# A change to a kernel

A Trainium2 kernel in Tile. Each change is traced through the code before it is run; then its result is given, and at the end why.

## The reference

~~~python
import jax, jax.numpy as jnp
from jax import lax
import numpy as np
D_MODEL = 1024
BATCH = 1
SEQ = 2048
DEPTH = 2
N_A_LAYERS = DEPTH // 2
N_B_LAYERS = DEPTH - N_A_LAYERS
CHUNK = 128
A_EXPAND = 2
A_WIDTH = A_EXPAND * D_MODEL
A_GROUPS = 16
A_GROUP_DIM = A_WIDTH // A_GROUPS
HEAD_DIM = 64
N_Q_HEADS = D_MODEL // HEAD_DIM
N_KV_HEADS = max(1, N_Q_HEADS // 8)
Q_PER_KV = N_Q_HEADS // N_KV_HEADS
B_WIDTH = N_Q_HEADS * HEAD_DIM
KV_WIDTH = N_KV_HEADS * HEAD_DIM
WINDOW = 128
ROPE_THETA = 10000.0
EPS = 1e-5
kernel_name = "yoco_gmlp_swa_sink_hybrid"
def rms_norm(x, g):
    xf = x.astype(jnp.float32)
    y = xf * lax.rsqrt(jnp.mean(xf * xf, axis=-1, keepdims=True) + EPS) * g.astype(jnp.float32)
    return y.astype(x.dtype)
def layer_norm(x, g, b):
    xf = x.astype(jnp.float32)
    mu = jnp.mean(xf, axis=-1, keepdims=True)
    xc = xf - mu
    var = jnp.mean(xc * xc, axis=-1, keepdims=True)
    y = xc * lax.rsqrt(var + EPS) * g.astype(jnp.float32) + b.astype(jnp.float32)
    return y.astype(x.dtype)
def rotary(x, pos):
    dh = x.shape[-1]
    inv_freq = ROPE_THETA ** (-jnp.arange(0, dh, 2, dtype=jnp.float32) / dh)
    ang = pos[:, None] * inv_freq[None, :]
    cos = jnp.cos(ang)[None, :, None, :].astype(x.dtype)
    sin = jnp.sin(ang)[None, :, None, :].astype(x.dtype)
    x1, x2 = jnp.split(x, 2, axis=-1)
    return jnp.concatenate([x1 * cos - x2 * sin, x2 * cos + x1 * sin], axis=-1)
def band(t):
    b, s, h, d = t.shape
    blk = t.reshape(b, s // CHUNK, CHUNK, h, d)
    prev = jnp.concatenate([jnp.zeros_like(blk[:, :1]), blk[:, :-1]], axis=1)
    return jnp.concatenate([prev, blk], axis=2)
def gmlp_mixer(h, w_in, ln_g, ln_b, ws, bs, w_out):
    b, s, _ = h.shape
    nc = s // CHUNK
    z = h @ w_in
    u, v, g = jnp.split(z, 3, axis=-1)
    v = layer_norm(v, ln_g, ln_b)
    v = v.reshape(b, nc, CHUNK, A_GROUPS, A_GROUP_DIM)
    causal = jnp.tril(jnp.ones((CHUNK, CHUNK), dtype=bool))
    wsm = jnp.where(causal[None], ws, jnp.zeros_like(ws)).astype(v.dtype)
    sv = jnp.einsum('gts,bcsgd->bctgd', wsm, v) + bs.T[:, :, None].astype(v.dtype)
    sv = sv.reshape(b, s, A_WIDTH)
    y = u * sv * jax.nn.silu(g)
    return y @ w_out
def swa_mixer(h, k_band, v_band, pos, w_in, b_q, sinks, w_out):
    b, s, _ = h.shape
    nb = s // CHUNK
    z = h @ w_in
    q, g = jnp.split(z, 2, axis=-1)
    q = (q + b_q).reshape(b, s, N_Q_HEADS, HEAD_DIM)
    q = rotary(q, pos).reshape(b, nb, CHUNK, N_KV_HEADS, Q_PER_KV, HEAD_DIM)
    scores = jnp.einsum('bnqhrd,bnkhd->bnhrqk', q, k_band).astype(jnp.float32) * (HEAD_DIM ** -0.5)
    qi = jnp.arange(CHUNK)[:, None]
    kj = jnp.arange(2 * CHUNK)[None, :]
    rel = kj - CHUNK - qi
    in_window = (rel <= 0) & (rel > -WINDOW)
    key_valid = (jnp.arange(nb)[:, None] * CHUNK + jnp.arange(2 * CHUNK)[None, :] - CHUNK) >= 0
    mask = in_window[None] & key_valid[:, None, :]
    scores = jnp.where(mask[None, :, None, None], scores, -jnp.inf)
    sink = sinks.astype(jnp.float32).reshape(N_KV_HEADS, Q_PER_KV)[None, None, :, :, None, None]
    m = jnp.maximum(jnp.max(scores, axis=-1, keepdims=True), sink)
    p = jnp.exp(scores - m)
    denom = jnp.sum(p, axis=-1, keepdims=True) + jnp.exp(sink - m)
    p = (p / denom).astype(v_band.dtype)
    o = jnp.einsum('bnhrqk,bnkhd->bnqhrd', p, v_band).reshape(b, s, B_WIDTH)
    y = o * jax.nn.silu(g)
    return y @ w_out
def setup_inputs(seed: int = 0) -> dict:
    key = jax.random.key(seed)
    ks = jax.random.split(key, 20)
    f32 = jnp.float32
    nrm = lambda k, shp, sc: jax.random.normal(k, shp, f32) * sc
    return {
        "x": nrm(ks[0], (BATCH, SEQ, D_MODEL), 1.0),
        "a_norm_g": 1.0 + nrm(ks[1], (N_A_LAYERS, D_MODEL), 0.02),
        "a_w_in": nrm(ks[2], (N_A_LAYERS, D_MODEL, 3 * A_WIDTH), D_MODEL ** -0.5),
        "a_ln_g": 1.0 + nrm(ks[3], (N_A_LAYERS, A_WIDTH), 0.02),
        "a_ln_b": nrm(ks[4], (N_A_LAYERS, A_WIDTH), 0.02),
        "a_ws": nrm(ks[5], (N_A_LAYERS, A_GROUPS, CHUNK, CHUNK), 0.5 * CHUNK ** -0.5),
        "a_bs": 1.0 + nrm(ks[6], (N_A_LAYERS, A_GROUPS, CHUNK), 0.02),
        "a_w_out": nrm(ks[7], (N_A_LAYERS, A_WIDTH, D_MODEL), 0.5 * A_WIDTH ** -0.5),
        "kv_norm_g": 1.0 + nrm(ks[8], (D_MODEL,), 0.02),
        "w_kv": nrm(ks[9], (D_MODEL, 2 * KV_WIDTH), D_MODEL ** -0.5),
        "b_kv": nrm(ks[10], (2 * KV_WIDTH,), 0.02),
        "b_norm_g": 1.0 + nrm(ks[11], (N_B_LAYERS, D_MODEL), 0.02),
        "b_w_in": nrm(ks[12], (N_B_LAYERS, D_MODEL, 2 * B_WIDTH), D_MODEL ** -0.5),
        "b_bq": nrm(ks[13], (N_B_LAYERS, B_WIDTH), 0.02),
        "b_sinks": nrm(ks[14], (N_B_LAYERS, N_Q_HEADS), 1.0),
        "b_w_out": nrm(ks[15], (N_B_LAYERS, B_WIDTH, D_MODEL), B_WIDTH ** -0.5),
        "final_norm_g": 1.0 + nrm(ks[16], (D_MODEL,), 0.02),
    }
def reference(x, a_norm_g, a_w_in, a_ln_g, a_ln_b, a_ws, a_bs, a_w_out, kv_norm_g, w_kv, b_kv,
              b_norm_g, b_w_in, b_bq, b_sinks, b_w_out, final_norm_g):
    b, s, _ = x.shape
    pos = jnp.arange(s, dtype=jnp.float32)
    h = x
    k_band = None
    v_band = None
    for l in range(DEPTH):
        if l < N_A_LAYERS:
            i = l
            h = h + gmlp_mixer(rms_norm(h, a_norm_g[i]), a_w_in[i], a_ln_g[i], a_ln_b[i],
                               a_ws[i], a_bs[i], a_w_out[i])
        else:
            if l == N_A_LAYERS:
                kv = rms_norm(h, kv_norm_g) @ w_kv + b_kv
                k, v = jnp.split(kv, 2, axis=-1)
                k = rotary(k.reshape(b, s, N_KV_HEADS, HEAD_DIM), pos)
                v = v.reshape(b, s, N_KV_HEADS, HEAD_DIM)
                k_band = band(k)
                v_band = band(v)
            i = l - N_A_LAYERS
            h = h + swa_mixer(rms_norm(h, b_norm_g[i]), k_band, v_band, pos,
                              b_w_in[i], b_bq[i], b_sinks[i], b_w_out[i])
    return rms_norm(h, final_norm_g)
_drawn_inputs = setup_inputs
def setup_inputs(seed=0):
    import zlib
    import numpy as np
    out = dict(_drawn_inputs(seed))
    spreads = {}
    factors = {'a_norm_g': 5.861,
     'a_ln_g': 8.0,
     'a_ln_b': 8.0,
     'a_bs': 8.0,
     'kv_norm_g': 8.0,
     'b_kv': 4.956,
     'b_norm_g': 8.0,
     'b_bq': 8.0,
     'b_sinks': 64.0,
     'final_norm_g': 8.179}
    for name, (base, spread) in spreads.items():
        noise = np.random.default_rng([zlib.crc32(name.encode()), seed]).standard_normal(out[name].shape)
        drawn = base * np.exp(spread * noise) if base else spread * noise
        out[name] = __import__('jax').numpy.asarray(drawn.astype(out[name].dtype))
    for name, factor in factors.items():
        out[name] = (out[name] * factor).astype(out[name].dtype)
    return out
~~~

## The kernel

This version passes the check below. Parts that the changes do not touch are left out, as marked.

~~~python
import heapq
from collections import deque
from contextlib import ExitStack
import numpy as np
import concourse.bass as bass
import concourse.tile as tile
from concourse import mybir
from concourse._compat import with_exitstack
from concourse.masks import make_identity
F32 = mybir.dt.float32
F32R = mybir.dt.float32r
I32 = mybir.dt.int32
AF = mybir.ActivationFunctionType
ALU = mybir.AluOpType
P = 128
S = 2048
D = 1024
KD = D // P
TB = 512
NB = S // TB
TT = TB // P
AW = 2048
NJ = AW // P
NQ = 4
HD = 64
RING = 6
EPS = 1e-5
SC = HD ** -0.5
NEG = -3.0e38
TH = 2
# ... lines 31 to 39 stand in the diff
RN2 = 5
TAIL1 = 3
TAIL2 = 4
TAIL_POOL = ()
GATE_ENG = 'V'
STEPS = ("11", "12", "s2", "s1", "s3", "s4", "22")
PLAIN = ("11", "12", "21", "22")
PIECES = "k00 k01 q00 q01 g00 q10 q11 g01 q20 q21 g10 q30 q31 g11 g20 g21 g30 g31".split()
ATT = [11, 12, 14, 15, 18, 20, 20, 22, 23, 26, 28, 28, 29, 31, 33, 35]
S_T = 4
# ... lines 50 to 54 left out
def trunk(ctx: ExitStack, tc: tile.TileContext, xT, wv, wug, wao, wkv, wqg, wbo, wsT, bs, gains, lngb,
          bq, bkv, sinks, rot, masks, out):
    nc = tc.nc
    V, A, G, PE = nc.vector, nc.scalar, nc.gpsimd, nc.tensor
    glob = ctx.enter_context(tc.tile_pool(name="glob", bufs=1))
    xcg = ctx.enter_context(tc.tile_pool(name="xcg", bufs=1))
    sm = ctx.enter_context(tc.tile_pool(name="sm", bufs=6))
    psum = ctx.enter_context(tc.tile_pool(name="psum", bufs=8, space=bass.MemoryType.PSUM))
    dram = ctx.enter_context(tc.tile_pool(name="dram", bufs=1, space=bass.MemoryType.DRAM))
    hD = [[dram.tile([P, TB], F32, name=f"h{b}_{k}", tag=f"h{b}_{k}") for k in range(KD)] for b in range(NB)]
    rD = [dram.tile([P, TB], F32, name=f"r{b}", tag=f"r{b}") for b in range(NB)]
    pD = [[dram.tile([P, TB], F32, name=f"p{b}_{k}", tag=f"p{b}_{k}") for k in range(KD)] for b in range(NB)]
# ... lines 67 to 74 stand in the diff
    gen = [None]
    def load(dst, src):
        nc.sync.dma_start(dst, src)
    def slot(dt=F32):
        return gen[0].tile([P, TB], dt, name="s", tag="s")
    def bank():
        return psum.tile([P, 512], F32, name="ps", tag="ps")
    ident = glob.tile([P, P], F32, name="ident")
    make_identity(nc, ident)
    ident_r = glob.tile([P, P], F32R, name="ident_r")
# ... lines 85 to 96 left out
    A.activation(warm, neghalf, AF.Square)
    g_sb = glob.tile([P, 4, KD], F32, name="g_sb")
    nc.sync.dma_start(g_sb, gains)
    a_g, kv_g, b_g, f_g = (g_sb[:, i, :] for i in range(4))
    def split(hi, lo, src, lo_eng=None):
        A.copy(hi, src)
        (lo_eng or V).tensor_tensor(lo, src, hi.bitcast(F32), ALU.subtract)
    def mm3(ps, ah, al, bh, bl, first, last):
        PE.matmul(ps, ah, bh, start=first, stop=False)
        PE.matmul(ps, ah, bl, start=False, stop=False)
        PE.matmul(ps, al, bh, start=False, stop=last)
# ... lines 108 to 111 left out
    now = [0]
    events = []
    def at(when, fn):
        heapq.heappush(events, (when, len(seq), fn))
        seq.append(0)
    seq = []
    def after(n, fn):
        at(now[0] + n, fn)
    def half():
# ... lines 121 to 138 stand in the diff
            if kind == "k" and j == 0:
                order += wkvD
            elif kind == "q" and j == 0:
                order += wqgD[2 * i:2 * i + 2]
            elif kind == "g":
                order.append(wqgD[8 + 2 * i + j])
        order += [wbo[i] for i in range(8)]
    ready = deque()
    wraw = [None]
    pos = [0]
    wtag = [0]
    def fetch():
        if pos[0] >= len(order):
# ... lines 152 to 163 stand in the diff
        wh, wl = w[:, :1024], w[:, 1024:]
        if src.shape[-1] == 2048:
            G.dma_start(w, src)
        else:
            raw = wraw[0].tile([P, 1024], F32, name="w_raw", bufs=W_RAW_BUFS)
# ... lines 169 to 174 stand in the diff
                break
            fetch()
        return ready.popleft()
    def sumsq_step(acc, src, eng=G):
        sq = slot()
        A.activation(sq, src, AF.Square)
        if acc is None:
            return sq
        eng.tensor_tensor(acc, acc, sq, ALU.add)
        return acc
    def by_token(mean, n):
        dg = slot()[:, :n * P].rearrange("p (c t) -> p c t", c=n)
        idb = ident[:, None, :].broadcast_to([P, n, P])
        V.tensor_tensor(dg, mean.rearrange("p (c t) -> p c t", c=n), idb, ALU.mult)
        m4 = sm.tile([P, n], F32, name="m4")
        V.tensor_reduce(m4, dg, mybir.AxisListType.X, ALU.add)
        V.tensor_scalar(m4, m4, EPS, None, ALU.add)
        r4 = sm.tile([P, n], F32, name="r4")
        G.tensor_tensor(r4, m4, neghalf.broadcast_to([P, n]), ALU.pow)
        return r4, dg, idb
    def rnorm(acc, done, wait=RN1, wait2=RN2, on_r4=None):
        ah, al = slot(F32R), slot(F32R)
        split(ah, al, acc, G)
        def first():
            ps = bank()
            PE.matmul(ps, inv_r, ah, start=True, stop=False)
            PE.matmul(ps, inv_r, al, start=False, stop=True)
            r4, _, idb = by_token(ps, TT)
            if on_r4:
                on_r4(r4)
            parts = []
            r4h = sm.tile([P, TT], F32R, name="r4h")
            V.tensor_copy(r4h, r4)
            r4l = sm.tile([P, TT], F32, name="r4l")
            V.tensor_tensor(r4l, r4, r4h.bitcast(F32), ALU.subtract)
            for z in (r4h.bitcast(F32), r4l):
                d = slot(F32R)
                V.tensor_tensor(d.rearrange("p (c t) -> p c t", c=TT), idb,
                                z[:, :, None].broadcast_to([P, TT, P]), ALU.mult)
                parts.append(d)
            def second():
                ps2 = bank()
                PE.matmul(ps2, ones_r, parts[0], start=True, stop=False)
                PE.matmul(ps2, ones_r, parts[1], start=False, stop=True)
                r = slot()
                A.copy(r, ps2)
                done(r)
            after(wait2, second)
        after(wait, first)
    def proj(xh, xl):
        wh, wl = weights()
        ps = bank()
        for k in range(KD):
            ks = slice(k * P, (k + 1) * P)
            mm3(ps, wh[:, ks], wl[:, ks], xh[k], xl[k], k == 0, k == KD - 1)
# ... lines 230 to 233 left out
    def hn_steps(b, hh, hl):
        box = []
        def step(k):
            if not hnt:
                hnt.extend(xcg.tile([P, 4 * TB], F32R, name="hn", tag=t) for t in ("11h", "11l", "12h", "12l"))
            if not box:
                r = slot()
                nc.sync.dma_start(r, rD[b])
                box.append(r)
            raw = slot()
            nc.sync.dma_start(raw, hD[b][k])
            V.tensor_tensor(raw, raw, box[0], ALU.mult)
            ks = slice((k % 4) * TB, (k % 4 + 1) * TB)
            h, l = (hnt[2 * (k // 4) + i][:, ks] for i in range(2))
            split(h, l, raw)
            hh.append(h)
            hl.append(l)
        return [lambda k=k: step(k) for k in range(KD)]
    with ExitStack() as actx:
        xca = actx.enter_context(tc.tile_pool(name="xca", bufs=1))
        ac = actx.enter_context(tc.tile_pool(name="ac", bufs=1))
        gen[0] = actx.enter_context(tc.tile_pool(name="gena", bufs=GEN_A))
        wraw[0] = actx.enter_context(tc.tile_pool(name="wra", bufs=1))
        lngb_sb = ac.tile([P, 2, NJ], F32, name="lngb_sb")
        ln_g, ln_b = lngb_sb[:, 0, :], lngb_sb[:, 1, :]
# ... lines 259 to 294 stand in the diff
            load(w3, wsT[:, 4 * q:4 * q + 4, :])
            load(c, bs[q * 512:(q + 1) * 512].partition_broadcast(P))
            def first():
                G.affine_select(out=w3, in_=w3, pattern=[[0, 4], [1, P]], base=0, channel_multiplier=-1,
                                compare_op=ALU.is_ge, fill=0.0)
            def second():
                ps = bank()
                PE.matmul(ps, ones, w, start=True, stop=True)
                for i in range(4):
                    ts, j = slice(i * P, (i + 1) * P), 4 * q + i
                    V.scalar_tensor_tensor(c[:, ts], ps[:, ts], ln_b[:, j:j + 1], c[:, ts], ALU.mult, ALU.add)
                    G.dma_start(wscD[j][:, :P], w[:, ts])
                    G.dma_start(wscD[j][:, P:], c[:, ts])
            after(2, first)
            after(5, second)
        def stat_steps(b):
            acc = [None]
            tiles = {}
            def fetch_x(k):
                tiles[k] = slot()
                load(tiles[k], xT[b, k])
            def step(k):
                acc[0] = sumsq_step(acc[0], tiles.pop(k), V)
# ... lines 318 to 352 stand in the diff
            G.tensor_tensor(a21, a11, a21, ALU.subtract)
            put(2, a21)
            G.tensor_tensor(a11, a22, a11, ALU.subtract)
            put(1, a11)
            G.tensor_tensor(a12, a12, a11, ALU.subtract)
            put(3, a12)
        pre_jobs = [(wkv[i], wkvD[i], kv_g[:, 4 * i:4 * i + 4], 4) for i in range(2)]
        pre_jobs += [(wqg[i], wqgD[i], b_g[:, 4 * (i % 2):4 * (i % 2) + 4], 4) for i in range(8)]
        pre_jobs += [(wqg[i], wqgD[i], b_g, 8) for i in range(8, 16)]
        def prescale(i):
            src, dst, g, nk = pre_jobs[i // 2]
            nk //= 2
            z = i % 2
            w = slot()
            load(w, src[:, z * 512:(z + 1) * 512])
# ... lines 368 to 374 stand in the diff
            product(a, "11", True)
            p1 = keep(a, 11)
            on_step(0)
            c = [bank() for _ in range(width)]
            product(c, "12", True)
            done(11, c, p1)
            on_step(1)
            product(a, "s2", False)
            u2 = keep(a, 12)
            on_step(2)
            c = [bank() for _ in range(width)]
            product(c, "s1", True)
            p5 = keep(c, 22)
            on_step(3)
            product(a, "s3", False)
            done(22, a, p5)
            on_step(4)
            product(c, "s4", False)
# ... lines 393 to 397 left out
        def copies(banks, quarter):
            out = []
            for ps in banks:
                t = slot()
                A.copy(t, ps)
                out.append(t)
            return out
        def by_columns(banks, n, first):
            xh, xl = X[n]
            for ps in banks:
                wh, wl = weights()
                for k in range(4):
                    cs, ts = slice(k * P, (k + 1) * P), slice(k * TB, (k + 1) * TB)
                    mm3c(ps, wh[:, cs], wl[:, cs], xh[:, ts], xl[:, ts], first and k == 0)
                half()
        def by_tokens(banks, n, first):
            xh, xl = X[n]
            for k in range(4):
                wh, wl = weights()
                for t, ps in enumerate(banks):
                    ts = slice(k * TB + t * P, k * TB + (t + 1) * P)
                    mm3c(ps, xh[:, ts], xl[:, ts], wh, wl, first and k == 0)
                half()
        def vphase(sb):
            st = [sm.tile([P, 4, 6], F32, name="bst", bufs=16) for _ in range(2 * TT)]
            for g in range(2):
                def done(quarter, banks, old):
                    col, ch = 2 * g + quarter // 10 - 1, TT * (quarter % 10 - 1)
                    for t, ps in enumerate(banks):
                        if old:
                            v = old[t]
                            V.tensor_tensor(v, ps, v, ALU.add)
                        else:
                            v = slot()
                            A.copy(v, ps)
                        V.bn_stats(st[ch + t][:, col, :], v)
                        G.dma_start(vD[sb][col][:, ch + t, :], v)
                chain_of(TT, by_tokens, copies, done, lambda s: None)
            return moments(st)
        def vphase_first():
            st = [sm.tile([P, 4, 6], F32, name="bst", bufs=16) for _ in range(2 * TT)]
            for c in range(4):
                for h in range(2):
                    banks = [bank() for _ in range(TT)]
                    for k in range(KD):
                        wh, wl = weights()
                        for t, ps in enumerate(banks):
                            ts = slice(t * P, (t + 1) * P)
                            mm3(ps, fx[h, k][0][:, ts], fx[h, k][1][:, ts], wh, wl, k == 0, k == KD - 1)
                        half()
                    for t, ps in enumerate(banks):
                        v = slot()
                        A.activation(v, ps, AF.Copy, scale=r4[h][:, t:t + 1])
                        A.dma_start(vD[0][c][:, TT * h + t, :], v)
                        V.bn_stats(st[TT * h + t][:, c, :], v)
            return moments(st)
        def moments(st):
            mv = sm.tile([P, 2 * TT, 2], F32, name="mv8", bufs=2)
            for t in range(2 * TT):
                V.bn_aggr(mv[:, t, :], st[t])
            rs = sm.tile([P, 2 * TT], F32, name="rs8", bufs=2)
            V.tensor_scalar(rs, mv[:, :, 1], EPS, None, ALU.add)
            G.tensor_tensor(rs, rs, neghalf.broadcast_to([P, 2 * TT]), ALU.pow)
            nb = sm.tile([P, 2 * TT], F32, name="nb8", bufs=2)
            V.scalar_tensor_tensor(nb, mv[:, :, 0], -1.0, rs, ALU.mult, ALU.mult)
            return nb, rs
        def load_v(sb, j):
            v = vtile().rearrange("p (c d) -> p c d", c=2 * TT)
            load(v, vD[sb][j // 4][:, :, (j % 4) * P:(j % 4 + 1) * P])
            wc = ac.tile([P, 256], F32, name="wc", bufs=3)
            load(wc, wscD[j])
            return v, wc
        def mix(j, ln, v, wc, us, sgs):
            nb, rs = ln
            for c in range(2 * TT):
                A.activation(v[:, c, :], v[:, c, :], AF.Identity, bias=nb[:, c:c + 1], scale=rs[:, c:c + 1])
            for h in range(2):
                psm = bank()
                for t in range(TT):
                    PE.matmul(psm[:, t * P:(t + 1) * P], v[:, h * TT + t, :], wc[:, :P], start=True, stop=True)
                sv = slot()
# ... lines 479 to 485 stand in the diff
            vs = []
            def done(quarter, banks, old):
                h = quarter % 10 - 1
                for i, ps in enumerate(banks):
                    if quarter == 21:
                        t = slot()
                        A.activation(t, ps, AF.Silu)
                    else:
                        t = old[i]
                        V.tensor_tensor(t, ps, t, ALU.add)
                        if quarter == 22:
                            A.activation(t, t, AF.Silu)
                    (us if quarter < 20 else sgs)[i][h] = t
            def on_step(s):
                if pend:
                    gate(pend, ln, s)
                if s == 4:
                    vs.extend(load_v(sb, j) for j in js)
                if s == 5 and ahead:
                    ahead()
                if next_set and s:
                    load_set(next_set, STEPS[s - 1])
                if next_set and s == 6:
                    load_set(next_set, STEPS[6])
            chain_of(2, by_columns, copies, done, on_step)
            return dict(js=js, us=us, sgs=sgs, vs=vs, key=(f"Y{kh}_", sb), jj=jj)
        def gate(pend, ln, s):
            if s < 2:
                mix(pend["js"][s], ln, *pend["vs"][s], pend["us"][s], pend["sgs"][s])
# ... lines 515 to 523 stand in the diff
                b, n = 2 * sb + quarter % 10 - 1, n + 4 * (quarter // 10 - 1)
                t = slot()
                load(t, pD[b][n] if kh else xT[b, n])
                out.append(t)
            return out
        def out_pair(sb, kh, m, acc, next_set, pend, ln, res, ahead):
            ns = (2 * m, 2 * m + 1)
            def keep(banks, quarter):
                out = res.pop(quarter)
                for ps, t in zip(banks, out):
                    V.tensor_tensor(t, ps, t, ALU.add)
                return out
            def done(quarter, banks, old):
                if old is None:
                    old = keep(banks, quarter)
                else:
                    for ps, t in zip(banks, old):
                        V.tensor_tensor(t, ps, t, ALU.add)
                for i, t in enumerate(old):
                    b, n = 2 * sb + quarter % 10 - 1, ns[i] + 4 * (quarter // 10 - 1)
                    if kh == 0:
                        G.dma_start(pD[b][n], t)
                    else:
                        G.dma_start(hD[b][n], t)
                        acc[b % 2] = sumsq_step(acc[b % 2], t)
            def on_step(s):
                if pend:
                    gate(pend, ln, s)
                if s in (0, 1, 4):
                    q = {0: 12, 1: 22, 4: 21}[s]
                    res[q] = res_loads(sb, kh, m, q)
                if s == 5 and ahead:
                    ahead()
                if next_set and s:
                    load_set(next_set, STEPS[s - 1])
# ... lines 559 to 565 stand in the diff
            quarter[q] = X[n]
        def first_x(h, k):
            t = slot()
            load(t, xT[h, k])
            return t
        def first_split(h, k, t):
            ks = slice((k % 4) * TB, (k % 4 + 1) * TB)
            hi, lo = (z[:, ks] for z in quarter[h, k // 4])
            A.activation(hi, t, AF.Copy, scale=a_g[:, k:k + 1])
            V.scalar_tensor_tensor(lo, t, a_g[:, k:k + 1], hi.bitcast(F32), ALU.mult, ALU.subtract)
            fx[h, k] = hi, lo
        box = [None, None]
# ... lines 578 to 584 stand in the diff
            if k in FIRST_W:
                fetch()
            first_split(0, k, xs[k])
        load(lngb_sb, lngb)
        for k in range(KD):
            after(ST0 + k // 2, lambda k=k: first_stat(0, k, xs[k], 1))
        ys = []
        for k in range(KD):
# ... lines 593 to 613 stand in the diff
                    after(3 + 3 * i // 2, lambda i=i: prescale(i))
                ln = vphase(sb)
            else:
# ... lines 617 to 625 stand in the diff
                res[11] = res_loads(sb, kh, m, 11)
            for kh in range(2):
                for jj in range(4):
# ... lines 629 to 640 stand in the diff
                    if m == 1:
                        nxt = ("Y1_", sb) if kh == 0 else ("X", 1) if sb == 0 else None
                    if sb and kh and m:
                        hn0 = ([], [])
                        for k, f in enumerate(hn_steps(0, *hn0)):
                            after(6 + k, f)
                    nx = 2 * kh + m + 1
                    out_pair(sb, kh, m, acc, nxt, pend, ln, res, (lambda: ahead(nx // 2, nx % 2)) if nx < 4 else None)
                    pend = None
            for h in range(2):
                rnorm(acc[h], lambda r, b=2 * sb + h: G.dma_start(rD[b], r))
    gen[0] = ctx.enter_context(tc.tile_pool(name="gen", bufs=GEN_B))
    bc = ctx.enter_context(tc.tile_pool(name="bc", bufs=1))
    qp = ctx.enter_context(tc.tile_pool(name="qp", bufs=2))
    wraw[0] = ctx.enter_context(tc.tile_pool(name="raw", bufs=W_RAW_BUFS))
# ... lines 656 to 667 left out
    def rope(src, nh, t0, nt, tab):
# ... lines 669 to 671 left out
        a, bb = slot()[:, :n], slot()[:, :n]
        av, bv = (z.rearrange("p (t h d) -> p t h d", t=nt, h=nh) for z in (a, bb))
        V.tensor_tensor(av, src, cs, ALU.mult)
        V.tensor_tensor(bv, src, sn, ALU.mult)
        a2, b2 = (z.rearrange("p (n f d) -> p n f d", f=2, d=32) for z in (a, bb))
        V.tensor_tensor(a2[:, :, 0, :], a2[:, :, 0, :], b2[:, :, 1, :], ALU.subtract)
        V.tensor_tensor(a2[:, :, 1, :], a2[:, :, 1, :], b2[:, :, 0, :], ALU.add)
        return a
    def natural(ps, t2, t, w2, hh, hl):
        for k in range(KD):
            wh, wl = w2[k // 4]
            ks = slice((k % 4) * 256, (k % 4 + 1) * 256)
            ts = slice(t * P, (t + 1) * P)
            mm3(ps[:, t2 * 256:(t2 + 1) * 256], hh[k][:, ts], hl[k][:, ts], wh[:, ks], wl[:, ks], k == 0, k == KD - 1)
        half()
    def kv_piece(b, tp, w2, hh, hl, tab):
        if not w2:
            w2.extend([weights(), weights()])
        ps = bank()
        for t2 in range(2):
            natural(ps, t2, 2 * tp + t2, w2, hh, hl)
        kvs = slot()
        kv3 = kvs.rearrange("p (t n) -> p t n", t=2)
        V.tensor_tensor(kv3, ps.rearrange("p (t n) -> p t n", t=2), bkv_sb[:, None, :].broadcast_to([P, 2, 256]),
                        ALU.add)
# ... lines 697 to 700 left out
        for t2 in range(2):
            sl = (c0 + t2) % RING
            ks = slot(F32R).rearrange("p (h s r d) -> p h s r d", h=2, s=2, r=2)
            src = kr[:, t2, :, None, :].broadcast_to([P, 2, 2, HD])
            A.copy(ks[:, :, 0], src)
            V.tensor_tensor(ks[:, :, 1], src, ks[:, :, 0].bitcast(F32), ALU.subtract)
            kss.append(ks)
            vsrc = kv3[:, t2, P:2 * P].rearrange("p (h d) -> p h d", h=2)
            A.copy(vst[:, sl, :, 0, :], vsrc)
            A.copy(vst[:, sl, :, 2, :], vsrc)
            V.tensor_tensor(vst[:, sl, :, 1, :], vsrc, vst[:, sl, :, 0, :].bitcast(F32), ALU.subtract)
        def turn():
            for t2 in range(2):
                sl = (c0 + t2) % RING
                pst = bank().bitcast(F32R)
                for i in range(4):
                    PE.transpose(pst[:, i * P:(i + 1) * P], kss[t2][:, i // 2, i % 2].rearrange("p r d -> p (r d)"),
                                 ident_r)
                A.copy(kst[:, :, :, sl, :], pst.bitcast(F32).rearrange("p (h s k) -> p h s k", h=2, s=2))
        after(K_T, turn)
    def q_piece(b, q, tp, w2, hh, hl, qT, tab):
        if not w2:
            w2.extend([weights(), weights()])
        ps = bank()
        for t2 in range(2):
            natural(ps, t2, 2 * tp + t2, w2, hh, hl)
        qs = slot()
# ... lines 728 to 732 left out
        for t2 in range(2):
# ... lines 734 to 748 left out
    def scores(b, q, t, qT):
# ... lines 750 to 758 left out
        for par in range(2):
# ... lines 760 to 766 left out
            s4 = ps.rearrange("p (i a k) -> p i a k", i=2, a=2)
# ... lines 768 to 786 left out
        rd = sm.tile([P, 4], F32, name="rd")
# ... lines 788 to 832 left out
    def outproj_b(b, yh, yl):
        hf, acc = [], [None]
        last = b + 1 == NB
# ... lines 836 to 864 left out
        ws = [weights() for _ in range(4)]
# ... lines 866 to 869 left out
        def tail_norm(hs):
            box = []
            def first():
                ps = bank()
                PE.matmul(ps[:, :256], inv_d, acc[0][:, hs], start=True, stop=True)
                r4, dg, idb = by_token(ps[:, :256], 2)
                V.tensor_tensor(dg, idb, r4[:, :, None].broadcast_to([P, 2, P]), ALU.mult)
                box.append(dg)
            def second():
                ps = bank()
                PE.matmul(ps[:, :256], ones, box[0], start=True, stop=True)
                r = slot()[:, :256]
                A.copy(r, ps[:, :256])
                box.append(r)
            def third():
                r = box[1]
                for n in range(KD):
                    eng = G if n in TAIL_POOL else V
# ... lines 888 to 890 left out
        for th in range(2):
# ... lines 892 to 905 left out
            first, second, third = tail_norm(hs)
# ... lines 907 to 915 left out
    for b in range(NB):
        tab = slot().rearrange("p (a t d) -> p a t d", a=2, t=TT)
        nc.sync.dma_start(tab, rot[b])
        hh, hl = hn0
        qT, yh, yl = {}, {}, {}
        os_, sgs = {}, {}
# ... lines 922 to 928 left out
        def attend(i, b=b, qT=qT, os_=os_, finish_quad=finish_quad):
# ... lines 930 to 933 left out
            def second():
                pT = turn_p(sp)
                def third():
                    values(q, t, pT, halves, os_[q])
                    if t == TT - 1:
                        finish_quad(q)
                after(T_PV, third)
# ... lines 941 to 947 left out
        for p in PIECES:
# ... lines 949 to 953 left out
            else:
                if j == 0:
                    sgs[i] = qp.tile([P, 2, TB], F32, name="sg")
# ... lines 957 to 962 left out
def _layout(i):
# ... lines 964 to 971 left out
    wv = w_in[:, AW:2 * AW].reshape(2, 4, P, 2, 2, 512)
# ... lines 973 to 1003 left out
def build(arrays):
    import concourse.bacc as _bacc
    nc = _bacc.Bacc("TRN2", target_bir_lowering=False, num_devices=1)
    args = [nc.dram_tensor(f"in_{n}", arrays[n].shape, F32, kind="ExternalInput").ap() for n in _INS]
    args.append(nc.dram_tensor("out_T", (D, S), F32, kind="ExternalOutput").ap())
# ... lines 1009 to 1017 left out
~~~

## The check

Each version is built for the chip and then run in the instruction-level simulator with its race detector on. The run must end, and the outputs must be finite and agree with the reference within bounds. A version can fail by a data race, a semaphore race, a deadlock, NaN or inf, wrong values, a read of memory that it has not written, or a refusal by the build. The simulator fills memory that was never written with NaN and refuses most reads of bytes that still belong to an earlier tile. Tile gives a tile its slot at its first write; tiles of one tag take their slots in the order in which the code first writes them, while other ready work may be reordered; a deadlock over slots is found when the kernel is built.

## Change 1, to the kernel above

~~~diff
--- before.py
+++ after.py
@@ -31,9 +31,9 @@
 W_RAW_BUFS = 2
 W_BUFS = 4
 LOOKAHEAD = 3
-GEN_A = 21
+GEN_A = 18
 GEN_B = 39
-RAW_A = 5
+RAW_A = 12
 ST0 = 1
 FIRST_W = (0, 2, 5)
 RN1 = 4
@@ -67,8 +67,8 @@
     rxD = [dram.tile([P, TB], F32, name=f"rx{b}", tag=f"rx{b}") for b in range(NB)]
     vD = [[dram.tile([P, 2 * TT, 512], F32, name=f"v{i}_{c}", tag=f"v{i}_{c}") for c in range(4)] for i in range(2)]
     wscD = [dram.tile([P, 256], F32, name=f"wsc{j}", tag=f"wsc{j}") for j in range(NJ)]
-    sumD = [[dram.tile([P, 2, 512], F32, name=f"su{i}_{n}", tag=f"su{i}_{n}") for n in range(4)] for i in range(16)]
-    setD = {(s, i): {n: dram.tile([P, 4, 2, TB], F32, name=f"{s}{i}_{n}", tag=f"{s}{i}_{n}") for n in STEPS}
+    sumD = [[dram.tile([P, 2, 512], F32, name=f"su{i}_{n}", tag=f"su{i}_{n}") for n in range(4)] for i in range(4)]
+    setD = {(s, i): {n: dram.tile([P, 4, TB], F32, name=f"{s}{i}_{n}", tag=f"{s}{i}_{n}") for n in STEPS}
             for s in ("X", "Y0_", "Y1_") for i in range(2)}
     wbD = [dram.tile([P, 2048], F32, name=f"wb{i}", tag=f"wb{i}") for i in range(18)]
     wkvD, wqgD = wbD[:2], wbD[2:]
@@ -121,18 +121,15 @@
         now[0] += 1
         while events and events[0][0] <= now[0]:
             heapq.heappop(events)[2]()
-    def piece(n, unit, quarters):
-        if n in PLAIN:
-            return quarters[PLAIN.index(n)]
-        return sumD[unit // 2][int(n[1]) - 1][:, unit % 2, :]
     order = []
     for i in range(2):
         if i == 0:
             order += [wv[c // 2, 2 * (c % 2) + k // 4, k % 4] for c in range(4) for _ in range(2) for k in range(KD)]
         else:
-            order += [piece(n, 24 + 4 * g + k, wv[g, :, k]) for g in range(2) for n in STEPS for k in range(4)]
-        order += [piece(n, j, wug[j]) for j0 in (0, 1, 2, 3, 8, 9, 10, 11) for n in STEPS for j in (j0, j0 + 4)]
-        order += [piece(n, 16 + j, wao[j]) for j0 in (0, 2, 4, 6) for n in STEPS for j in (j0, j0 + 1)]
+            order += [wv[g, PLAIN.index(n), k] if n in PLAIN else sumD[2 * g + k // 2][int(n[1]) - 1][:, k % 2, :]
+                      for g in range(2) for n in STEPS for k in range(4)]
+        order += [(n, wug, j) for j0 in (0, 1, 2, 3, 8, 9, 10, 11) for n in STEPS for j in (j0, j0 + 4)]
+        order += [(n, wao, j) for j0 in (0, 2, 4, 6) for n in STEPS for j in (j0, j0 + 1)]
     for b in range(NB):
         for p in PIECES:
             kind, i, j = p[0], int(p[1]), int(p[2])
@@ -152,12 +149,8 @@
             return
         src = order[pos[0]]
         pos[0] += 1
-        if src.shape[-1] == 512:
-            raw = wraw[0].tile([P, 512], F32, name="w_raw", bufs=RAW_A)
-            load(raw, src)
-            w = wraw[0].tile([P, 1024], F32R, name="wa", bufs=W_BUFS)
-            split(w[:, :512], w[:, 512:], raw)
-            ready.append((w[:, :512], w[:, 512:]))
+        if isinstance(src, tuple) or src.shape[-1] == 512:
+            ready.append(fetch_a(src))
             return
         w = xcg.tile([P, 2048], F32R, name="w", tag=("s2h", "s2l", "s1h", "s1l")[wtag[0] % 4])
         wtag[0] += 1
@@ -169,6 +162,39 @@
             load(raw, src)
             split(wh, wl, raw)
         ready.append((wh, wl))
+    units = {}
+    def fetch_a(src):
+        def rd(src):
+            t = wraw[0].tile([P, 512], F32, name="w_raw", bufs=RAW_A)
+            load(t, src)
+            return t
+        def split_a(raw):
+            w = wraw[0].tile([P, 1024], F32R, name="wa", bufs=W_BUFS)
+            split(w[:, :512], w[:, 512:], raw)
+            return w[:, :512], w[:, 512:]
+        if not isinstance(src, tuple):
+            return split_a(rd(src))
+        n, ws, j = src
+        q, key = ws[j], (id(ws), j)
+        u = units.setdefault(key, {})
+        if n == "11":
+            u["11"] = rd(q[0])
+            u["21"], u["22"] = rd(q[2]), rd(q[3])
+            return split_a(u["11"])
+        if n == "12":
+            u["12"] = rd(q[1])
+            w = split_a(u["12"])
+            G.tensor_tensor(u["22"], u["21"], u["22"], ALU.add)
+            G.tensor_tensor(u["21"], u["11"], u["21"], ALU.subtract)
+            G.tensor_tensor(u["11"], u["22"], u["11"], ALU.subtract)
+            G.tensor_tensor(u["12"], u["12"], u["11"], ALU.subtract)
+            return w
+        if n == "s3":
+            u["last"] = rd(q[3])
+        w = split_a(u.pop({"s2": "11", "s1": "22", "s3": "21", "s4": "12", "22": "last"}[n]))
+        if n == "22":
+            del units[key]
+        return w
     def weights():
         while len(ready) < LOOKAHEAD:
             if pos[0] >= len(order):
@@ -259,36 +285,39 @@
         X = {}
         def vtile(dt=F32):
             return ac.tile([P, 1024], dt, name="vp", bufs=2)
-        def hltile():
-            return ac.tile([P, 1024], F32R, name="hl", bufs=2)
         def new_set(n):
             pool = xca if n in ("s3", "s4", "22") else xcg
             X[n] = [pool.tile([P, 4 * TB], F32R, name="x" + z, tag=n + z) for z in "hl"]
         def load_set(key, n):
-            new_set(n)
-            for z in range(2):
-                G.dma_start(X[n][z].rearrange("p (k t) -> p k t", k=4), setD[key][n][:, :, z, :].bitcast(F32R))
-        def combos(q11, q12, q21, q22, eng):
-            yield q11
-            yield q21
-            t1 = slot()
-            eng.tensor_tensor(t1, q12, q11, ALU.subtract)
-            eng.tensor_tensor(q11, q22, t1, ALU.subtract)
-            yield q11
-            yield t1
-            eng.tensor_tensor(q12, q22, q12, ALU.subtract)
-            yield q12
-            yield q22
-            eng.tensor_tensor(q21, q21, q11, ALU.subtract)
-            yield q21
-        late = []
-        def put_dram(dst, t, eng=None):
-            while len(late) > 1:
-                late.pop(0)()
-            hl = hltile()
-            split(hl[:, :TB], hl[:, TB:], t, eng)
-            late.append(lambda: A.dma_start(dst, hl.rearrange("p (z t) -> p z t", z=2).bitcast(F32)))
-            after(1, lambda: late and late.pop(0)())
+            tiles = []
+            for k in range(4):
+                t = slot()
+                load(t, setD[key][n][:, k])
+                tiles.append(t)
+            def second():
+                new_set(n)
+                for k in range(4):
+                    ks = slice(k * TB, (k + 1) * TB)
+                    split(X[n][0][:, ks], X[n][1][:, ks], tiles[k])
+            after(1, second)
+        def combos(q11, q12, q21, q22, key, k):
+            put = lambda n, t: G.dma_start(setD[key][n][:, k], t)
+            put("11", q11)
+            put("12", q21)
+            put("s4", q22)
+            yield
+            t1, t2 = slot(), slot()
+            G.tensor_tensor(t1, q12, q11, ALU.subtract)
+            put("s1", t1)
+            G.tensor_tensor(t2, q22, t1, ALU.subtract)
+            put("s2", t2)
+            yield
+            t3, t4 = slot(), slot()
+            G.tensor_tensor(t3, q22, q12, ALU.subtract)
+            put("s3", t3)
+            G.tensor_tensor(t4, q21, t2, ALU.subtract)
+            put("22", t4)
+            yield
         def load_consts(q):
             w, c = slot(), slot()
             w3 = w.rearrange("p (j t) -> p j t", j=4)
@@ -318,35 +347,44 @@
                 if k == KD - 1:
                     rnorm(acc[0], lambda r: G.dma_start(rxD[b], r))
             return [lambda k=k: (k < KD and fetch_x(k), k > 1 and step(k - 2)) for k in range(KD + 2)]
-        def x_steps(sb, k):
-            gens, qs = [], []
+        def x_steps(sb, k, tag):
+            qs, its = [], []
             def begin():
-                for h in range(2):
-                    ts = [slot() for _ in range(3)]
-                    for t, src in zip(ts, (rxD[2 * sb + h], xT[2 * sb + h, k], xT[2 * sb + h, k + 4])):
-                        load(t, src)
-                    qs.append(ts)
-            def norm():
-                for r, x1, x2 in qs:
-                    for t, n in ((x1, k), (x2, k + 4)):
-                        V.scalar_tensor_tensor(t, t, a_g[:, n:n + 1], r, ALU.mult, ALU.mult)
-                gens.append(combos(qs[0][1], qs[1][1], qs[0][2], qs[1][2], V))
-            def step(n):
-                put_dram(setD["X", sb][n][:, k], next(gens[0]))
-            return [begin, lambda: None, norm] + [lambda n=n: step(n) for n in STEPS]
-        def sum_job(i, bufs):
-            src = wug[2 * i:2 * i + 2] if i < 8 else wao[2 * i - 16:2 * i - 14]
-            a11, a12, a21, a22 = bufs()
+                t = xcg.tile([P, 2048], F32, name="xq", tag=tag)
+                qs.extend(t[:, i * TB:(i + 1) * TB] for i in range(4))
+                if sb:
+                    for i, z in enumerate(qs):
+                        load(z, xT[2 + i // 2, k + 4 * (i % 2)])
+                    rs.extend(slot() for _ in range(2))
+                    for h in range(2):
+                        load(rs[h], rxD[2 + h])
+                else:
+                    rs.extend(r0[h] for h in range(2))
+            rs = []
+            def norm(i):
+                h, n = i // 2, k + 4 * (i % 2)
+                if sb:
+                    V.scalar_tensor_tensor(qs[i], qs[i], a_g[:, n:n + 1], rs[h], ALU.mult, ALU.mult)
+                else:
+                    hi, lo = fx[h, n]
+                    G.tensor_tensor(qs[i], hi.bitcast(F32), lo.bitcast(F32), ALU.add)
+                    V.tensor_tensor(qs[i], qs[i], rs[h], ALU.mult)
+            def norms(h):
+                norm(2 * h)
+                norm(2 * h + 1)
+            def step():
+                if not its:
+                    its.append(combos(qs[0], qs[2], qs[1], qs[3], ("X", sb), k))
+                next(its[0])
+            return [begin, lambda: None, lambda: norms(0), lambda: norms(1), step, step, step]
+        def sum_job(i):
+            t = [xcg.tile([P, 2048], F32, name="qa", tag=tag) for tag in ("11h", "11l")]
+            a11, a12, a21, a22 = (t[z // 2][:, (z % 2) * 1024:(z % 2 + 1) * 1024] for z in range(4))
             for t, q in ((a21, 2), (a22, 3), (a11, 0), (a12, 1)):
-                load(t.rearrange("p (u c) -> p u c", u=2), src[:, q].rearrange("u p c -> p u c"))
+                load(t.rearrange("p (u c) -> p u c", u=2),
+                     wv[i // 2, q, 2 * (i % 2):2 * (i % 2) + 2].rearrange("u p c -> p u c"))
             after(2, lambda: quarter_sums(a11, a12, a21, a22, lambda n, t: G.dma_start(
                 sumD[i][n], t.rearrange("p (u c) -> p u c", u=2))))
-        def v_sum_job(g, k):
-            a11, a12, a21, a22 = (slot() for _ in range(4))
-            for t, q in ((a21, 2), (a22, 3), (a11, 0), (a12, 1)):
-                load(t, wv[g, q, k])
-            after(2, lambda: quarter_sums(a11, a12, a21, a22, lambda n, t: G.dma_start(
-                sumD[12 + 2 * g + k // 2][n][:, k % 2, :], t)))
         def quarter_sums(a11, a12, a21, a22, put):
             G.tensor_tensor(a22, a21, a22, ALU.add)
             put(0, a22)
@@ -368,7 +406,14 @@
             def second():
                 w3 = w.rearrange("p (k n) -> p k n", k=nk)
                 G.tensor_tensor(w3, w3, g[:, z * nk:(z + 1) * nk, None].broadcast_to([P, nk, 512 // nk]), ALU.mult)
-                put_dram(dst.rearrange("p (s n) -> p s n", s=2)[:, :, z * 512:(z + 1) * 512], w, G)
+                for i, t in enumerate((slot(F32R), slot(F32R))):
+                    if i == 0:
+                        A.copy(t, w)
+                        hi = t
+                    else:
+                        G.tensor_tensor(t, w, hi.bitcast(F32), ALU.subtract)
+                for i, t in enumerate((hi, t)):
+                    G.dma_start(dst[:, i * 1024 + z * 512:i * 1024 + (z + 1) * 512], t.bitcast(F32))
             after(2, second)
         def chain_of(width, product, keep, done, on_step):
             a = [bank() for _ in range(width)]
@@ -479,7 +524,7 @@
                 V.scalar_tensor_tensor(sv.rearrange("p (c t) -> p c t", c=TT), psm.rearrange("p (c t) -> p c t", c=TT),
                                        ln_g[:, j:j + 1], wc[:, None, P:].broadcast_to([P, TT, P]), ALU.mult, ALU.add)
                 V.tensor_tensor(us[h], us[h], sv, ALU.mult)
-                G.tensor_tensor(us[h], us[h], sgs[h], ALU.mult)
+                V.tensor_tensor(us[h], us[h], sgs[h], ALU.mult)
         def ug_pair(sb, kh, jj, ln, pend, next_set, ahead):
             js = (8 * kh + jj, 8 * kh + jj + 4)
             us, sgs = [[None, None] for _ in js], [[None, None] for _ in js]
@@ -515,9 +560,9 @@
                 return
             if s == 2:
                 u = pend["us"]
-                pend["it"] = combos(u[0][0], u[0][1], u[1][0], u[1][1], G)
-            for n in STEPS[2 * s - 4:2 * s - 2]:
-                put_dram(setD[pend["key"]][n][:, pend["jj"]], next(pend["it"]))
+                pend["it"] = combos(u[0][0], u[0][1], u[1][0], u[1][1], pend["key"], pend["jj"])
+            if s < 5:
+                next(pend["it"])
         def res_loads(sb, kh, m, quarter):
             out = []
             for n in (2 * m, 2 * m + 1):
@@ -559,7 +604,7 @@
                 if next_set and s == 6:
                     load_set(next_set, STEPS[6])
             chain_of(2, by_columns, keep, done, on_step)
-        fx, r4 = {}, {}
+        fx, r4, r0 = {}, {}, {}
         quarter = {}
         for q, n in (((0, 0), "s1"), ((0, 1), "s3"), ((1, 0), "s4"), ((1, 1), "22")):
             new_set(n)
@@ -578,7 +623,7 @@
         def first_stat(h, k, t, wait):
             box[h] = sumsq_step(box[h], t, V)
             if k == KD - 1:
-                rnorm(box[h], lambda r: G.dma_start(rxD[h], r), wait, 4, lambda z: r4.update({h: z}))
+                rnorm(box[h], lambda r: r0.update({h: r}), wait, 4, lambda z: r4.update({h: z}))
         xs = []
         for k in range(KD):
             xs.append(first_x(0, k))
@@ -593,21 +638,20 @@
             after(1 + k // 2, lambda k=k: ys.append(first_x(1, k)))
             after(3 + k // 2, lambda k=k: first_split(1, k, ys[k]))
             after(6 + k // 2, lambda k=k: first_stat(1, k, ys[k], 2))
-        spare = [("11h", "11l"), ("12h", "12l"), ("s2h", "s2l")]
-        def spare_bufs():
-            tags = spare.pop(0)
-            spare.append(tags)
-            tiles = [xcg.tile([P, 2048], F32, name="qa", tag=t) for t in tags]
-            return [t[:, z * 1024:(z + 1) * 1024] for t in tiles for z in range(2)]
-        for i in range(12):
-            after(5 + 4 * i, lambda i=i: sum_job(i, spare_bufs))
+        for i in range(4):
+            after(6 + 6 * i, lambda i=i: sum_job(i))
         for k in range(4):
-            for i, f in enumerate(x_steps(0, k)):
-                after(18 + 9 * k + i, f)
+            for i, f in enumerate(x_steps(0, k, ("12h", "12l")[k % 2])):
+                after(18 + 6 * k + i, f)
+            for i, f in enumerate(x_steps(1, k, ("s2h", "s2l")[k % 2])):
+                after(36 + 6 * k + i, f)
+        for b in range(2, 4):
+            for i, f in enumerate(stat_steps(b)):
+                after(11 + 10 * (b - 2) + i, f)
         for q in range(4):
             after(14 + 4 * q, lambda q=q: load_consts(q))
-        for i, n in enumerate(("11", "12", "s2", "s1", "s3")):
-            after(57 + i, lambda n=n: load_set(("X", 0), n))
+        for i, n in ((50, "11"), (53, "12"), (58, "s1"), (60, "s3"), (62, "s2")):
+            after(i, lambda n=n: load_set(("X", 0), n))
         for sb in range(2):
             if sb:
                 for i in range(36):
@@ -617,9 +661,6 @@
                 ln = vphase_first()
                 load_set(("X", 0), "s4")
                 load_set(("X", 0), "22")
-                for b in range(2, 4):
-                    for i, f in enumerate(stat_steps(b)):
-                        after(8 + 48 * (b - 2) + 4 * i, f)
             pend = None
             res = {}
             def ahead(kh, m, sb=sb, res=res):
@@ -629,12 +670,6 @@
                     last = kh == 1 and jj == 3
                     pend = ug_pair(sb, kh, jj, ln, pend, ("Y0_", sb) if last else None, (lambda: ahead(0, 0)) if last else None)
             acc = [None, None]
-            if sb == 0:
-                for k in range(4):
-                    for i, f in enumerate(x_steps(1, k)):
-                        after(8 + 9 * k + i, f)
-                for i in range(8):
-                    after(3 + 5 * i, lambda i=i: v_sum_job(i // 4, i % 4))
             for kh in range(2):
                 for m in range(2):
                     nxt = None
~~~

### Trace

1. The diff, hunk by hunk.
- Constants: `GEN_A` 21 to 18 (tag `s` in gena), `RAW_A` 5 to 12 (tag `w_raw`).
- DRAM: `sumD` 16 to 4 entries; `setD` tiles become `[P, 4, TB]`, with no hi/lo axis.
- `order`: entries for `wug`/`wao` become tuples; `wv` entries are explicit.
- `fetch`/`fetch_a`: quarter sums are formed in SBUF, in `w_raw` tiles held in `units`.
- `hltile` and `put_dram` go; `load_set` loads four slots and splits one half later; `combos` writes `setD` itself.
- `x_steps` uses xcg tiles (`12h/12l`, `s2h/s2l`), `r0` for sb 0 and `rxD` for sb 1; `sum_job` covers only `wv`, in `11h/11l`.
- `prescale`: splits into two slots. `mix`: one product moves from G to V. `gate`: steps 2 to 4 drive `combos`.
- `first_stat`: keeps r in `r0`. Schedule: `sum_job`, `x_steps` for both sb, `stat_steps` and `load_set` all move into the first v phase.

2. SBUF space. `w_raw` grows by 7 tiles of 512*4 = 2048 bytes: +14336. gena shrinks by 3 tiles of 2048: -6144. The `hl` tag had 2 tiles of 4096: -8192. The net is 0 bytes. No growth, so the space question closes.

3. Are the new sums right? Old: put(0) is a21+a22, put(2) is a11-a21, put(1) is put(0)-a11, put(3) is a12-put(1), with `int(n[1]) - 1` as the index. New: `u["22"]` = 21+22 (s1), `u["21"]` = 11-21 (s3), `u["11"]` = s1-11 (s2), `u["12"]` = 12-s2 (s4). The pop map takes s2 from "11", s1 from "22", s3 from "21", s4 from "12", and "22" from a fresh `rd(q[3])`. These are equal. `u["11"]` is split at n "11", before it is overwritten at "12", and Tile tracks that write-after-read.

4. Can `w_raw` run out? Per pair: 3+3 tiles at "11", 2 more at "12" gives 8; s2 frees 2 (6), s1 frees 2 (4), s3 adds 2 and frees 2, s4 and "22" free the rest. The peak is 8 against 12. Taken strictly in rotation, allocation 12 of the stream (the next pair's first "22") needs allocation 0, freed at s2. Closed.

5. `combos`. Old order of yields: q11, q21, q22-t1, t1, q22-q12, q22, q21-s2, for 11, 12, s2, s1, s3, s4, 22. New puts: "11" q11, "12" q21, "s4" q22, "s1" t1, "s2" t2 = q22-t1, "s3" t3 = q22-q12, "22" t4 = q21-t2. They match. `x_steps` passes qs[0], qs[2], qs[1], qs[3], where index i holds h = i//2 and column k+4*(i%2), so this is (h0,k), (h1,k), (h0,k+4), (h1,k+4), as before.

6. `sumD`. The job for i loads `wv[i // 2, q, 2*(i%2):...]` and writes `sumD[i]`; the reader takes `sumD[2 * g + k // 2][...][:, k % 2, :]`. g=1, k=3 gives sumD[3], unit 1, and the writer i=3 loaded units 2 and 3 of g=1. The jobs fall at halves 6, 12, 18, 24 (+2), long before the second v phase. Closed.

7. Tag reuse in xcg and xca. `vphase_first` makes 4*2*8 = 64 halves; the h=0 matmuls of c=3 end at half 56. `load_set` s1 at 58 takes its tiles at 59, s3 at 61; both held fx of h=0. s2 at 62 follows the last `xq` of sb 1 (54 to 60). 12 at 53 follows `xq` of sb 0 (last at 42). 11 at 50 follows `qa` (last 26). s4 and 22 come after the phase. These close.

8. `r0` for sb 0. `first_stat(0, 7)` runs at ST0+3 = 4, its first() at 5, its second() at 9. For h=1: 6+3 = 9, then 11, then 15. `x_steps(0, 0)` begins at 18 and reads `r0[h]` there. Both keys exist.

9. `rxD` for sb 1. Who writes `rxD[2]` and `rxD[3]`? Only `rnorm(acc[0], lambda r: G.dma_start(rxD[b], r))` in `stat_steps(b)`, reached at k == KD-1.
- b=2: events at 11+i for i = 0..9. i=9 runs `step(7)` at half 20. `rnorm` defaults are `wait=RN1` = 4 and `wait2=RN2` = 5: first() at 24, second() and the write at 29.
- b=3: events at 21+i. `step(7)` runs at half 30, first() at 34, second() with `done(r)` at 39.
- Readers: `after(36 + 6 * k + i, f)`. For k=0, i=0, `begin` runs at half 36, and for h=1 issues `load(rs[1], rxD[3])`.

10. Could both counts have different bases? All these `after` calls are made in one stretch of straight loops with no `half()` between them, so `now` is the same. `half` pops events only when their time is <= `now`, so 39 is never run at 36. Could `begin` delay the read? It calls `load` directly; only the norms come later (38 and 39). The read of `rxD[3]` is therefore traced three halves before the only write of that tile. Tile derives dependencies from trace order, so the later write is ordered after the read, never the read after it. For k=1 the begin is at 42, after the write, so only the k=0 read is bad. The b=2 read (29 against 36) is sound.

11. Is `rxD[3]` filled by anything else? `first_stat` now writes no `rxD` tile, and before the change wrote only rxD[0] and rxD[1]. Nothing else writes it. The tile has no first write at that moment, so the load takes bytes never written, which would be NaN if let through into `setD["X", 1]` at k=0.

12. Remaining places. `prescale`: hi goes to columns z*512, lo to 1024+z*512 of `dst`, matching `w[:, :1024], w[:, 1024:]`. `mix`: V multiplies two SBUF slots in place, which is legal. Slots: at half 4 about 8 ys, 2 xs, acc, sq, ah and al are live, 14 of 18. `load_set` inside a chain replaces `X[n]` one half after step s, when STEPS[s-1] has already been used.

13. Weighing. The read of `rxD[3]` at half 36 against its first write at 39 is certain on every schedule, because it lies in trace order. No race is expected, since the tracked order puts the write second. NaN further on would be a consequence; the first fault met is the read of a tile never written, whether the build or the simulator reports it. The forecast is a failure as an unwritten read.

Verdict before the run: it reads memory that it has not written, or goes out of bounds (chance of passing: 4 in 100).

### Result

The version produced NaN or inf.

~~~text
NonfiniteError: rx3_140 has 65536 nan elements, 100%
~~~

## Trying a fix

Step 9 found this fault: the `rx3` tile in the message is `rxD[3]`, and its 65536 NaN elements are the whole 128 by 512 tile, loaded at half 36 before its write at half 39. The repair must start the sb 1 `x_steps` after half 39.

~~~diff
--- before.py
+++ after.py
@@ -645,5 +645,5 @@
                 after(18 + 6 * k + i, f)
             for i, f in enumerate(x_steps(1, k, ("s2h", "s2l")[k % 2])):
-                after(36 + 6 * k + i, f)
+                after(40 + 5 * k + i, f)
         for b in range(2, 4):
             for i, f in enumerate(stat_steps(b)):
~~~

The first `begin` now falls at half 40, after `rxD[3]` is written at 39. The begins are at 40, 45, 50 and 55, so each of `s2h` and `s2l` is free again before its next use, and the last step at 61 precedes the new `s2` set at 63. The added overlap with `load_set` holds about nine slots of 18 in trace order. What remains is a fault that the NaN hid in the new sums or sets. Chance of passing: 85 in 100.

The patched version passed the check.

The run confirms the cause, and the patched version passes; it was not run on a chip. It cures the fault: `load(rs[h], rxD[2 + h])` is now traced after the write. Given up are four halves of the first start. "The repair must start the sb 1 `x_steps` after half 39" is too strong: earlier `stat_steps` would also put the write first. The spacing of 5 was not tested alone. One half of margin remains.

## Why change 1 failed

Tile traces dependencies in issue order, so a load that is issued before the only write of its tile has nothing to wait for.

A chip would be harmed too (not run): feature blocks 0 and 4 of the fourth token block, which `x_steps(1, 0, ...)` handles, would be scaled by whatever DRAM held.

Before the change, the sb 1 `x_steps` were queued only after the `ug_pair` loop that followed `stat_steps`.

The trace in hindsight. Step 9 decided the case, and step 10 correctly showed that the two counts share a base and that only the k = 0 read is early. Step 13 missed the kind of failure when it forecast "a failure as an unwritten read": the check reported NaN, not a refused read. Step 1 is false in saying that `sum_job`, `x_steps` for both sb, `stat_steps` and `load_set` "all move into the first v phase": `sum_job`, the sb 0 `x_steps` and the `load_set` calls for 11, 12, s2, s1 and s3 were already queued before `vphase_first`, and only `stat_steps`, the sb 1 `x_steps` and the sums of `wv` (`v_sum_job` before, `sum_job` now) moved there. Other counts hold on recounting: 0 bytes net, peak 8 of 12 in `w_raw`, 64 halves, `r0` at 9 and 15. Step 12 leans on left-out lines of `chain_of` for its claim about `load_set`. The patched version passing settles the doubts in steps 2 to 8 and 12 for the simulator only.

To carry over. When a change moves a producer or a consumer of a tile in a hand-written `after` schedule, add the nested delays (here `RN1` + `RN2` after the last step) and check, for every index, that the write is issued before the first read.
